# A change to a kernel

A Trainium2 kernel in raw Bass. Each change is traced through the code before it is run; then its result is given, and at the end why.

## The inputs

From the reference program:

~~~python
D_MODEL = 1024
BATCH = 1
SEQ = 1024
DEPTH = 1
D_CONV = D_MODEL
CONV_K = 3
HEAD_DIM = 64
N_HEADS = 16
N_KV_HEADS = 4
GROUP = N_HEADS // N_KV_HEADS
D_ATTN = N_HEADS * HEAD_DIM
D_KV = N_KV_HEADS * HEAD_DIM
WINDOW = 128
BLOCK = 128
ROT_DIM = HEAD_DIM // 4
ROPE_THETA = 500000.0
ATTN_SCALE = 1.0 / math.sqrt(HEAD_DIM)
NEG_INF = -1e30
D_FF = ((8 * D_MODEL // 3 + 255) // 256) * 256
EPS = 1e-5
IN_WIDTHS = (D_CONV, D_CONV, D_CONV, D_ATTN, D_KV, D_KV, D_MODEL, D_MODEL)
N_IN = sum(IN_WIDTHS)
SPLIT_POINTS = tuple(int(v) for v in np.cumsum(IN_WIDTHS)[:-1])
kernel_name = "hybrid_gated_conv_swa_sink_block"
_drawn_inputs = setup_inputs
def setup_inputs(seed: int = 0) -> dict:
    key = jax.random.key(seed)
    ks = jax.random.split(key, 13)
    f32 = jnp.float32
    def w(k, shape, fan_in):
        return jax.random.normal(k, shape, f32) * (fan_in ** -0.5)
    def gain(k, shape):
        return 1.0 + 0.05 * jax.random.normal(k, shape, f32)
    return {
        "x": jax.random.normal(ks[0], (BATCH, SEQ, D_MODEL), f32),
        "g_mix": gain(ks[1], (DEPTH, D_MODEL)),
        "w_in": w(ks[2], (DEPTH, D_MODEL, N_IN), D_MODEL),
        "conv_w": w(ks[3], (DEPTH, CONV_K, D_CONV), CONV_K),
        "attn_sinks": 0.5 * jax.random.normal(ks[4], (DEPTH, N_HEADS), f32),
        "w_conv_out": w(ks[5], (DEPTH, D_CONV, D_MODEL), D_CONV),
        "w_attn_out": w(ks[6], (DEPTH, D_ATTN, D_MODEL), D_ATTN),
        "w_o": w(ks[7], (DEPTH, D_MODEL, D_MODEL), D_MODEL),
        "g_ffn": gain(ks[8], (DEPTH, D_MODEL)),
        "w_gate_up": w(ks[9], (DEPTH, D_MODEL, 2 * D_FF), D_MODEL),
        "w_down": w(ks[10], (DEPTH, D_FF, D_MODEL), D_FF),
        "g_final": gain(ks[11], (D_MODEL,)),
    }
def setup_inputs(seed=0):
    import zlib
    import numpy as np
    out = dict(_drawn_inputs(seed))
    spreads = {}
    factors = {'attn_sinks': 8.0}
    for name, (base, spread) in spreads.items():
        noise = np.random.default_rng([zlib.crc32(name.encode()), seed]).standard_normal(out[name].shape)
        drawn = base * np.exp(spread * noise) if base else spread * noise
        out[name] = __import__('jax').numpy.asarray(drawn.astype(out[name].dtype))
    for name, factor in factors.items():
        out[name] = (out[name] * factor).astype(out[name].dtype)
    return out
~~~

## The kernel

This version passes the check below. Parts that the changes do not touch are left out, as marked.

~~~python
from contextlib import ExitStack, contextmanager
import numpy as np
import concourse.bass as bass
from concourse import mybir
F32 = mybir.dt.float32
F32R = mybir.dt.float32r
U8 = mybir.dt.uint8
ALU = mybir.AluOpType
ACT = mybir.ActivationFunctionType
AX = mybir.AxisListType
P = 128
D = 1024
S = 1024
KT = D // P
HALF = 512
HEAD = 64
# ... lines 17 to 19 left out
PAIRS = N_KV // 2
NB = S // P
UNITS = PAIRS * NB
D_FF = ((8 * D // 3 + 255) // 256) * 256
FT = D_FF // P
CHUNKS = (8, 8, 6)
# ... lines 26 to 31 left out
T_Q = T_K + PAIRS
T_GATE = T_Q + KT
T_CONV = T_GATE + 2 * KT
T_CO = T_CONV + 3 * KT
T_AO = T_CO + KT
T_WO = T_AO + KT
T_UP = []
T_DOWN = []
_t = T_WO + KT
for _f in CHUNKS:
    T_UP.append(_t)
    T_DOWN.append(_t + 2 * _f)
    _t += 2 * _f + KT
TILES = _t
# ... lines 46 to 52 stand in the diff
def by_two(engine, first, last):
    with engine.Fori(0, (last - first) // 2) as i:
        yield i * 2 + first
def block_kernel(nc, x_t, w_stream, gains, conv_w, sinks, out_t, consts, gate_scratch):
    with ExitStack() as ctx:
        def sb(name, shape, dt=F32):
            return ctx.enter_context(nc.sbuf_tensor(name, shape, dt))
        def sem(name):
            return ctx.enter_context(nc.semaphore(name))
        def psum(name, shape):
            return ctx.enter_context(nc.psum_tensor(name, shape, F32))
        w_raw = [sb(f"w_raw{i}", [P, KT * P]) for i in range(2)]
        w_hi = [sb(f"w_hi{i}", [P, KT * P], F32R) for i in range(2)]
        w_lo = [sb(f"w_lo{i}", [P, KT * P], F32R) for i in range(2)]
# ... lines 67 to 70 left out
        rstd = sb("rstd", [P, S])
        rstd_sq = sb("rstd_sq", [P, S])
        work_a = sb("work_a", [P, S])
        work_b_at = nc.sbuf_base
        work_b = sb("work_b", [P, S + 8])
        work_c_at = nc.sbuf_base
        work_c = sb("work_c", [P, S])
# ... lines 78 to 81 left out
        bias_table = sb("bias_table", [P, 2 * UNITS + 1])
        prev_bias = sb("prev_bias", [P, 1])
        zero = sb("zero", [P, 1])
        gain = sb("gain", [P, 3 * KT])
        taps = sb("taps", [P, 3 * KT])
        sink = sb("sink", [P, 2 * UNITS * GROUP])
# ... lines 88 to 118 left out
        c_hi = sb("c_hi", [P, KT, S], F32R)
        c_lo = sb("c_lo", [P, KT, S], F32R)
        ssq_hi = nc.alloc_sbuf_tensor_at("ssq_hi", [P, S], F32R, offset=work_b_at)
        ssq_lo = nc.alloc_sbuf_tensor_at("ssq_lo", [P, S], F32R, offset=work_c_at)
        WD_COLS = CHUNKS[-1] * P
        wd_hi = nc.alloc_sbuf_tensor_at("wd_hi", [P, KT - 2, WD_COLS], F32R, offset=h_at)
        wd_lo = nc.alloc_sbuf_tensor_at("wd_lo", [P, KT - 2, WD_COLS], F32R, offset=h_at + KT * S * 4)
        slot_ps = [psum(f"slot_ps{i}", [P, S]) for i in range(2)]
        scores_ps = psum("scores_ps", [P, S])
        spare_ps = psum("spare_ps", [P, S])
        turn_ps = spare_ps[:, 0:GROUP * P]
        attn_ps = spare_ps[:, GROUP * P:2 * GROUP * P]
        def feature_tile(kt):
            pair, head = kt // GROUP, kt % GROUP
            v = m[:].rearrange("p (a b t q) -> p a b t q", a=PAIRS, b=NB, t=GROUP)
            return v[:, pair, :, head, :]
        def blocks(ap):
            return ap.rearrange("p (b q) -> p b q", b=NB)
        def residual(n):
            return m[:, n * S:(n + 1) * S]
        gains_loaded = sem("gains_loaded")
        consts_loaded = sem("consts_loaded")
        x_loaded = [sem(f"x_loaded{i}") for i in range(len(X_LOADS))]
        raw_loaded = [sem(f"raw_loaded{i}") for i in range(2)]
        table_loaded = sem("table_loaded")
        first_hi = sem("first_hi")
        first_split = sem("first_split")
        raw_hi = sem("raw_hi")
        weights_split = sem("weights_split")
        setup_done = sem("setup_done")
        tile_done = sem("tile_done")
        psum_read = sem("psum_read")
        h_hi_ready = sem("h_hi_ready")
        h_lo_ready = sem("h_lo_ready")
        c_hi_ready = sem("c_hi_ready")
        c_lo_ready = sem("c_lo_ready")
# ... lines 155 to 158 left out
        rms_ready = sem("rms_ready")
# ... lines 160 to 188 left out
        attn_stored = sem("attn_stored")
# ... lines 190 to 196 left out
        silu_tanh = sem("silu_tanh")
        silu_gate = sem("silu_gate")
        ffn_act = sem("ffn_act")
        y_scaled = sem("y_scaled")
        out_dve = sem("out_dve")
        out_pool = sem("out_pool")
# ... lines 203 to 208 stand in the diff
            return p < LAST_PIECE or n >= KT - POOL_OUT
        def pool_scaled_before(p, n):
            return p * KT + (n if p < LAST_PIECE else n - (KT - POOL_OUT))
        def rstd_count(p):
            return 2 + PIECES[p][1] // RECIP
# ... lines 214 to 245 stand in the diff
            with by_two(sp, T_GATE + 4, T_CONV + 4) as t:
                for j in range(2):
                    load_weights(t + j, j, t + (j - 1))
                    sp.wait_ge(gate_tanh, t + (j - (T_GATE + 3)))
                    sp.dma_start(gate_scratch[bass.ds(t + (j - (T_GATE + 4)), 1), :, :].rearrange("a p n -> (a p) n"),
                                 gate_buf[j][:, 0:S]).then_inc(gate_stored[j], 16)
            with by_two(sp, T_CONV + 4, T_CO + 2) as t:
                for j in range(2):
                    load_weights(t + j, j, t + (j - 1))
            for i in range(2):
                sp.wait_ge(gate_stored[i], 16 * KT)
            sp.wait_ge(conv_gated, KT)
            sp.wait_ge(conv_tap, 3 * KT)
            def reload(j, t, n, source, done):
                sp.wait_ge(psum_read, t - 1)
                sp.dma_start(reload_buf[j][:, 0:S], source[bass.ds(n, 1), :, :].rearrange("a p n -> (a p) n")
                             ).then_inc(done[j], 16)
                load_weights(t + 2, j, t + 1)
            with by_two(sp, 0, 2 * KT) as n:
                for j in range(2):
                    reload(j, n + (T_CO + j), n + j, gate_scratch, gate_loaded)
            with by_two(sp, 0, KT) as n:
                for j in range(2):
                    reload(j, n + (T_WO + j), n + j, x_t, x_reloaded)
            with by_two(sp, T_UP[0] + 2, TILES) as t:
                for j in range(2):
                    load_weights(t + j, j, t + (j - 1))
            for p, (a, b) in enumerate(PIECES):
                for n in range(KT):
                    if scaled_by_pool(p, n):
                        sp.wait_ge(out_pool, pool_scaled_before(p, n) + 1)
                    else:
                        sp.wait_ge(out_dve, n + 1)
                    sp.dma_start(out_t[n][:, a:b], residual(n)[:, a:b]).then_inc(out_stored, 16)
            sp.wait_ge(out_stored, 16 * KT * len(PIECES))
        @block.gpsimd
        def _(pool):
            pool.memset(zero[:], 0.0).then_inc(setup_done, 1)
            pool.memset(mean_w[:].bitcast(F32), 1.0 / D).then_inc(setup_done, 1)
# ... lines 285 to 313 stand in the diff
                for i, (lo, whole, hi) in enumerate((
                        (q_lo[par][:], m[:, bass.ds(n * (GROUP * P), GROUP * P)], q_hi[par][:]),
                        (k_lo[par][:], keys[:, bass.ds(n * P, 2 * P)], k_hi[par][:]),
                        (v_by_head[1], v, v_by_head[0]))):
# ... lines 318 to 340 stand in the diff
                for n in range(KT):
                    if scaled_by_pool(p, n):
                        pool.wait_ge(y_scaled, p * KT + n + 1)
                        y = residual(n)[:, a:b]
# ... lines 345 to 376 stand in the diff
                    tile(t + 1, 1, rhs, k_tiles=k_tiles)
            def mean_square(n, pieces=((0, HALF), (HALF, S))):
                pe.wait_ge(ssq_split, 2 * n)
                for a, b in pieces:
                    cols = slice(a, b)
                    nc.tensor.matmul(scores_ps[:, cols], mean_w[:], ssq_hi[:, cols], start=True, stop=False)
                    last = nc.tensor.matmul(scores_ps[:, cols], mean_w[:], ssq_lo[:, cols],
                                            start=False, stop=True)
                last.then_inc(mean_done, 1)
            def turn_values(i):
                pe.wait_ge(psum_read, T_V + i + 1)
# ... lines 388 to 407 stand in the diff
                u = n * 2 + h
                if h == 0:
                    pe.wait_ge(unit_hi, n * 3 + 2)
                    pe.wait_ge(unit_lo, n * 3 + 2)
                if not isinstance(u, int) or u > 0:
                    pe.wait_ge(scores_merged, u)
                rows = slice(h * HEAD, (h + 1) * HEAD)
                for t in range(GROUP):
                    dst = scores_ps[:, t * 2 * P:(t + 1) * 2 * P]
                    q_cols = slice(t * P, (t + 1) * P)
                    for i, (q, k) in enumerate(((q_hi, k_hi), (q_lo, k_hi), (q_hi, k_lo))):
                        last = nc.tensor.matmul(dst, q[par][rows, q_cols], k[par][rows, :],
                                                start=(i == 0), stop=(i == 2))
                last.then_inc(scores_done, 1)
            def turn_probs(u):
                pe.wait_ge(probs_ready, u + 1)
                if not isinstance(u, int) or u > 0:
                    pe.wait_ge(pt_masked, u * 2)
                for t in range(GROUP):
                    last = nc.tensor.transpose(turn_ps[:, t * P:(t + 1) * P], prob[:, t, :], ident[:])
                last.then_inc(probs_turned, 1)
            def weigh_values(par, h, u):
                pe.wait_ge(pt_hi_ready, u * 2 + 2)
                pe.wait_ge(pt_lo_ready, u * 2 + 2)
                if not isinstance(u, int) or u > 0:
                    pe.wait_ge(attn_stored, u)
                n = 0
                for pt_of, v_block in ((0, 1), (1, 0)):
                    v = v_both[par][:, v_block, h].rearrange("p a d -> p (a d)")
                    for p in (pt_hi, pt_lo):
                        last = nc.tensor.matmul(attn_ps, v, p[pt_of][:], start=(n == 0), stop=(n == 3))
                        n += 1
                last.then_inc(pv_done, 1)
            def attention_step(n, par, h, first_unit=False):
                u = n * 2 + h
                if not (first_unit and h == 0):
                    score(n, par, h)
                if not first_unit:
                    if h == 0:
                        pe.wait_ge(unit_hi, n * 3)
                        pe.wait_ge(unit_lo, n * 3)
                    weigh_values(1 - par, h, u - 2)
# ... lines 450 to 461 stand in the diff
            with by_two(pe, 2, UNITS) as n:
                for par in range(2):
                    for h in range(2):
                        attention_step(n + par, par, h)
            pe.wait_ge(unit_hi, 3 * UNITS)
            pe.wait_ge(unit_lo, 3 * UNITS)
            weigh_values(1, 0, 2 * UNITS - 2)
            turn_probs(2 * UNITS - 1)
            tile(T_CONV, 0, H)
            weigh_values(1, 1, 2 * UNITS - 1)
            tile(T_CONV + 1, 1, H)
            tiles(T_CONV + 2, T_CO, H)
            tiles(T_CO, T_AO, C, ready=(c_hi_ready, c_lo_ready, 0))
            tiles(T_AO, T_WO, H, ready=(h_hi_ready, h_lo_ready, KT))
            tiles(T_WO, T_UP[0], C, ready=(c_hi_ready, c_lo_ready, KT))
            c_base = 2 * KT
# ... lines 478 to 485 stand in the diff
                    tiles(T_DOWN[c], T_DOWN[c] + KT, C, k_tiles=width, ready=(c_hi_ready, c_lo_ready, c_base))
                    c_base += width
            def down(i, k_tiles):
                (a, b), n = PIECES[i // KT], i % KT
                hi, lo = (w_hi[n], w_lo[n]) if n < 2 else (wd_hi[:, n - 2, :], wd_lo[:, n - 2, :])
# ... lines 491 to 501 stand in the diff
                    pe.wait_ge(c_lo_ready, c_base + width - 1)
                down(i, range(width - 1))
            pe.wait_ge(c_hi_ready, c_base + width)
            pe.wait_ge(c_lo_ready, c_base + width)
            for i in range(2):
# ... lines 507 to 514 stand in the diff
                    mean_square(2 + p, (PIECES[p - 1],))
            mean_square(3 + LAST_PIECE, (PIECES[-1],))
        @block.scalar
        def _(act):
            def copy(dst, src, done):
                return nc.scalar.activation(dst, src, ACT.Copy).then_inc(done, 1)
            act.wait_ge(setup_done, 5)
            copy(inv_denom[:, 0:1], zero[:], table_loaded)
            act.wait_ge(gains_loaded, 16)
            for k in range(KT):
                act.wait_ge(x_loaded[x_load_of(k)], 16)
                nc.scalar.activation(h_hi[:, k, :], residual(k), ACT.Copy, scale=gain[:, k:k + 1]
                                     ).then_inc(h_hi_ready, 1)
            def rms(n):
# ... lines 529 to 531 left out
                nc.scalar.activation(rstd[:], scores_ps[:], ACT.Sqrt, bias=eps[:]).then_inc(rms_ready, 1)
            for k in range(KT):
                if k >= 2:
                    act.wait_ge(square_added, k - 1)
                nc.scalar.activation(square_buf[k % 2][:, 0:S], residual(k), ACT.Square
                                     ).then_inc(square_ready, 1)
            rms(1)
            for i in range(PAIRS):
                act.wait_ge(v_turned, i + 1)
                copy(values[:, P + i * S:P + (i + 1) * S], scores_ps[:], v_stored)
            def split_qk(n, par):
                copy(q_hi[par][:], m[:, bass.ds(n * (GROUP * P), GROUP * P)], unit_hi)
                copy(k_hi[par][:], keys[:, bass.ds(n * P, 2 * P)], unit_hi)
            def split_v(n, par, first=False):
                if not first:
                    act.wait_ge(pv_done, n * 2 + (-2))
                copy(v_both[par][:, :, :, 0, :].rearrange("p b h d -> p (b h) d"),
                     values[:, bass.ds(n * P, 2 * P)].rearrange("p (x d) -> p x d", d=HEAD), unit_hi)
# ... lines 550 to 569 left out
            def move_lo(u):
                act.wait_ge(pv_done, u + 1)
                if not isinstance(u, int) or u > 0:
                    act.wait_ge(attn_stored, u)
# ... lines 574 to 580 left out
            def gate(n, par, first):
                act.wait_ge(psum_read, n + (T_GATE + 1))
                if not first:
                    act.wait_ge(gate_stored[par], n * 8 + (-8 * par))
# ... lines 585 to 623 left out
            act.wait_ge(tile_done, T_CO)
            act.wait_ge(attn_stored, 2 * UNITS)
# ... lines 626 to 630 left out
            for n in range(KT):
                act.wait_ge(psum_read, T_WO + n + 1)
                nc.scalar.activation(h_hi[:, n, :], residual(n), ACT.Copy, scale=gain[:, KT + n:KT + n + 1]
                                     ).then_inc(h_hi_ready, 1)
                if n:
                    act.wait_ge(square_added, KT + n)
                nc.scalar.activation(work_c[:], residual(n), ACT.Square).then_inc(square_ready, 1)
            rms(2)
            f_base = 0
            for c, width in enumerate(CHUNKS):
                with act.Fori(0, width) as f:
                    act.wait_ge(psum_read, f * 2 + (T_UP[c] + 1))
                    nc.scalar.activation(work_b[:, 0:S], work_a[:], ACT.Tanh, scale=0.5).then_inc(silu_tanh, 1)
                    act.wait_ge(ffn_act, f + (f_base + 1))
                    copy(c_hi[:, bass.ds(f, 1), :].rearrange("p a s -> p (a s)"), work_c[:], c_hi_ready)
                f_base += width
            def final_rms(p):
                a, b = PIECES[p]
                act.wait_ge(mean_done, 3 + p)
                nc.scalar.activation(rstd[:, a:b], scores_ps[:, a:b], ACT.Sqrt, bias=eps[:]
                                     ).then_inc(rms_ready, 1)
            i = 0
            for p, (a, b) in enumerate(PIECES):
                for n in range(KT):
                    act.wait_ge(psum_read, T_DOWN[-1] + i + 1)
# ... lines 656 to 669 left out
        def _(dve):
            V = nc.vector
            def leave_psum(out, in1, t_plus_1, slot, ps=None):
                dve.wait_ge(tile_done, t_plus_1)
                V.tensor_tensor(out, (ps or slot_ps[slot])[:], in1, ALU.mult).then_inc(psum_read, 1)
            def lo_half(out, whole, hi, done):
                return V.tensor_tensor(out, whole, hi.bitcast(F32), ALU.subtract).then_inc(done, 1)
            def add_square(k, n, src):
# ... lines 678 to 680 left out
                else:
                    dve.wait_ge(square_added, n * KT + k)
                    V.tensor_tensor(rstd_sq[:], rstd_sq[:], src, ALU.add).then_inc(square_added, 1)
            def norm(n):
# ... lines 685 to 687 left out
                dve.wait_ge(rms_ready, n)
                V.reciprocal(rstd[:], rstd[:]).then_inc(rstd_ready, 1)
# ... lines 690 to 693 left out
            for k in range(KT):
                dve.wait_ge(x_loaded[x_load_of(k)], 16)
                dve.wait_ge(h_hi_ready, k + 1)
                V.scalar_tensor_tensor(h_lo[:, k, :], residual(k), gain[:, k:k + 1],
                                       h_hi[:, k, :].bitcast(F32), ALU.mult, ALU.subtract
                                       ).then_inc(h_lo_ready, 1)
# ... lines 700 to 703 left out
            lo_half(ssq_lo[:], rstd_sq[:], ssq_hi[:], ssq_split)
            dve.wait_ge(consts_loaded, 16 * N_CONSTS)
            V.tensor_copy(take_cur[:].rearrange("p (t k) -> p t k", t=GROUP),
                          prob[:, 0, :].unsqueeze(1).to_broadcast([P, GROUP, P])).then_inc(mask_ready, 1)
            V.tensor_copy(prev_bias[:], bias_table[:, 0:1]).then_inc(bias_set, 1)
            norm(1)
            for i in range(PAIRS):
                leave_psum(v_feature[i][:], rstd[:], T_V + i + 1, i % 2)
            V.tensor_tensor(rstd_sq[:], rstd[:], rstd[:], ALU.mult).then_inc(rstd_sq_ready, 1)
            swap = [i ^ (ROT // 2) if i < ROT else i for i in range(32)]
            def rope(i, t_plus_1, slot, dst, first=False, ps=None):
                leave_psum(work_a[:], rstd[:], t_plus_1, slot, ps)
                if not first:
                    dve.wait_ge(roped, i)
                dve.wait_ge(psum_read, t_plus_1)
                V.stream_shuffle(work_b[:, 0:S], work_a[:], swap).then_inc(swapped, 1)
                V.tensor_tensor(work_c[:], work_a[:], rope_cos[:], ALU.mult).then_inc(cos_part, 1)
                dve.wait_ge(swapped, i + 1)
                V.tensor_tensor(work_b[:, 0:S], work_b[:, 0:S], rope_sin[:], ALU.mult).then_inc(sin_part, 1)
                dve.wait_ge(cos_part, i + 1)
                dve.wait_ge(sin_part, i + 1)
                c, b = work_c[:], work_b[:, 0:S]
                if len(dst.shape) == 3:
                    c, b = blocks(c), blocks(b)
# ... lines 728 to 734 stand in the diff
                rope_q(i)
            dve.wait_ge(mask_ready, 1)
            def begin_softmax(u):
                dve.wait_ge(prev_copied, u + 1)
                V.tensor_scalar(prev_bias[:], bias_table[:, bass.ds(u + 1, 1)], 1.0, None, ALU.mult
                                ).then_inc(bias_set, 1)
                by_head = scores_ps[:].rearrange("p (t w k) -> p t w k", t=GROUP, w=2)
# ... lines 742 to 746 left out
                V.scalar_tensor_tensor(top[:], row_max[:], SCALE, sink[:, bass.ds(u * GROUP, GROUP)],
                                       ALU.mult, ALU.max).then_inc(top_ready, 1)
                dve.wait_ge(top_ready, u + 1)
                V.tensor_scalar(neg_max[:], top[:], -1.0, None, ALU.mult).then_inc(shift_ready, 1)
                V.tensor_tensor(sink_arg[:], sink[:, bass.ds(u * GROUP, GROUP)], top[:], ALU.subtract
                                ).then_inc(sink_arg_ready, 1)
            def end_softmax(u):
                dve.wait_ge(exp_done, u * (GROUP + 1) + (GROUP + 1))
                V.tensor_tensor(denom[:], exp_sum[:], sink_exp[:], ALU.add).then_inc(denom_ready, 1)
# ... lines 756 to 758 left out
                V.tensor_tensor(prob[:], prob[:], inv_denom[:].unsqueeze(2).to_broadcast([P, GROUP, P]),
                                ALU.mult).then_inc(probs_ready, 1)
            def mask_probs(u, first=False):
# ... lines 762 to 765 left out
                V.tensor_tensor(pt_cur[:], by_head, keep_cur[:].unsqueeze(1).to_broadcast([P, GROUP, P]),
                                ALU.mult).then_inc(pt_masked, 1)
                dve.wait_ge(pt_masked, u * 2 + 1)
                V.tensor_tensor(pt_prev[:], by_head, pt_cur[:], ALU.subtract).then_inc(pt_masked, 1)
# ... lines 770 to 773 left out
            def store_attention(n, h, u):
                rows = slice(h * HEAD, (h + 1) * HEAD)
                dve.wait_ge(pv_done, u + 1)
                dve.wait_ge(lo_moved, u + 1)
                V.tensor_tensor(m[rows, bass.ds(n * (GROUP * P), GROUP * P)], attn_ps[0:HEAD, :],
                                of_lo[0:HEAD, :], ALU.add).then_inc(attn_stored, 1)
# ... lines 780 to 807 left out
            last = 2 * UNITS - 1
# ... lines 809 to 814 left out
            dve.wait_ge(gate_tanh, UNITS)
# ... lines 816 to 818 left out
            def conv(f, slot):
                t = f * 3 + T_CONV
                leave_psum(work_a[:], rstd_sq[:], t + 1, slot)
                dve.wait_ge(psum_read, t + 1)
                leave_psum(padded[:, 2:S + 2], work_a[:], t + 2, 1 - slot)
                dve.wait_ge(psum_read, t + 2)
                tap = lambda j: taps[:, bass.ds(f * 3 + j, 1)]
                V.tensor_scalar(work_c[:], padded[:, 2:S + 2], tap(2), None, ALU.mult).then_inc(conv_tap, 1)
                for j in (1, 0):
                    dve.wait_ge(conv_tap, f * 3 + (2 - j))
                    V.scalar_tensor_tensor(work_c[:], padded[:, j:S + j], tap(j), work_c[:],
                                           ALU.mult, ALU.add).then_inc(conv_tap, 1)
                leave_psum(work_a[:], rstd[:], t + 3, slot)
                dve.wait_ge(psum_read, t + 3)
                dve.wait_ge(conv_tap, f * 3 + 3)
                V.tensor_tensor(work_c[:], work_c[:], work_a[:], ALU.mult).then_inc(conv_gated, 1)
                dve.wait_ge(c_hi_ready, f + 1)
                lo_half(c_lo[:, bass.ds(f, 1), :].rearrange("p a s -> p (a s)"), work_c[:],
                        c_hi[:, bass.ds(f, 1), :].rearrange("p a s -> p (a s)"), c_lo_ready)
                dve.wait_ge(c_lo_ready, f + 1)
# ... lines 839 to 842 left out
            for n in range(KT):
                dve.wait_ge(h_hi_ready, KT + n + 1)
                lo_half(blocks(h_lo[:, n, :]), feature_tile(n), blocks(h_hi[:, n, :]), h_lo_ready)
            for n in range(KT):
                dve.wait_ge(gate_loaded[n % 2], 16 * (n // 2 + 1))
                dve.wait_ge(tile_done, T_CO + n + 1)
                dve.wait_ge(h_lo_ready, 2 * KT)
                V.scalar_tensor_tensor(feature_tile(n), blocks(reload_buf[n % 2][:, 0:S]), 1.0,
                                       blocks(slot_ps[n % 2][:]), ALU.add, ALU.mult).then_inc(psum_read, 1)
            for n in range(KT):
                g = KT + n
                dve.wait_ge(gate_loaded[g % 2], 16 * (g // 2 + 1))
                dve.wait_ge(tile_done, T_AO + n + 1)
                dve.wait_ge(c_lo_ready, KT + n)
                V.scalar_tensor_tensor(work_c[:], reload_buf[g % 2][:, 0:S], 1.0, slot_ps[n % 2][:],
                                       ALU.add, ALU.mult).then_inc(psum_read, 1)
                dve.wait_ge(psum_read, T_AO + n + 1)
                V.tensor_tensor(blocks(work_c[:]), blocks(work_c[:]), feature_tile(n), ALU.add
                                ).then_inc(branches_added, 1)
                dve.wait_ge(c_hi_ready, KT + n + 1)
                lo_half(c_lo[:, n, :], work_c[:], c_hi[:, n, :], c_lo_ready)
            for n in range(KT):
                dve.wait_ge(x_reloaded[n % 2], 16 * (n // 2 + 1))
                dve.wait_ge(tile_done, T_WO + n + 1)
                dve.wait_ge(branches_added, KT)
                V.scalar_tensor_tensor(residual(n), slot_ps[n % 2][:], 0.5, reload_buf[n % 2][:, 0:S],
                                       ALU.mult, ALU.add).then_inc(psum_read, 1)
                dve.wait_ge(h_hi_ready, 2 * KT + n + 1)
                dve.wait_ge(psum_read, T_WO + n + 1)
                V.scalar_tensor_tensor(h_lo[:, n, :], residual(n), gain[:, KT + n:KT + n + 1],
                                       h_hi[:, n, :].bitcast(F32), ALU.mult, ALU.subtract
                                       ).then_inc(h_lo_ready, 1)
# ... lines 875 to 898 stand in the diff
                    with by_two(dve, 0, KT) as n:
                        for j in range(2):
                            dve.wait_ge(tile_done, n + (T_DOWN[c] + j + 1))
                            acc = m[:, bass.ds(n * S + j * S, S)]
                            V.scalar_tensor_tensor(acc, slot_ps[j][:], 0.5, acc, ALU.mult, ALU.add
                                                   ).then_inc(psum_read, 1)
            def final_rstd(p, a):
                dve.wait_ge(rms_ready, 3 + p)
                V.reciprocal(rstd[:, a:a + RECIP], rstd[:, a:a + RECIP]).then_inc(rstd_ready, 1)
            i = 0
# ... lines 909 to 915 stand in the diff
                        V.tensor_copy(rstd_sq[:, a:b], final_square(i, b - a)).then_inc(square_added, 1)
                    else:
                        dve.wait_ge(square_added, 2 * KT + i)
                        V.tensor_tensor(rstd_sq[:, a:b], rstd_sq[:, a:b], final_square(i, b - a), ALU.add
                                        ).then_inc(square_added, 1)
                    if p > 0:
# ... lines 922 to 926 left out
                lo_half(ssq_lo[:, a:b], rstd_sq[:, a:b], ssq_hi[:, a:b], ssq_split)
# ... lines 928 to 931 left out
            for n in range(KT - POOL_OUT):
                dve.wait_ge(y_scaled, LAST_PIECE * KT + n + 1)
                y = residual(n)[:, a:b]
                V.tensor_tensor(y, y, rstd[:, a:b], ALU.mult).then_inc(out_dve, 1)
def shape_constants():
# ... lines 937 to 940 left out
    bias_table = np.zeros((P, 2 * UNITS + 1), f32)
# ... lines 942 to 951 left out
def pack_weights(w_in, w_conv_out, w_attn_out, w_o, w_gate_up, w_down):
    def cols(w, first, n):
# ... lines 954 to 961 left out
    parts = [cols(w_in, v, PAIRS), cols(w_in, k, PAIRS), cols(w_in[:, q:q + D][:, features], 0, KT),
# ... lines 963 to 965 left out
    for width in CHUNKS:
# ... lines 967 to 1003 left out
~~~

## The check

Each version is built for the chip and then run in the instruction-level simulator with its race detector on. The run must end, and the outputs must be finite and agree with the reference within bounds. A version can fail by a data race, a semaphore race, a deadlock, NaN or inf, wrong values, a read of memory that it has not written, or a refusal by the build. The simulator fills memory that was never written with NaN and refuses most reads of bytes that still belong to an earlier tile.

## Change 1, to the kernel above

~~~diff
--- before.py
+++ after.py
@@ -46,7 +46,7 @@
 assert sum(CHUNKS) == FT and TILES % 2 == 0
 PIECES = ((0, 512), (512, 768), (768, 1024))
 RECIP = 256
-X_LOADS = ((0, 1), (1, 2), (2, 4), (4, 6), (6, 8))
+X_LOADS = ((0, 1), (1, 2), (2, 3), (3, 4), (4, 6), (6, 8))
 def x_load_of(k):
     return next(i for i, (a, b) in enumerate(X_LOADS) if a <= k < b)
 @contextmanager
@@ -203,6 +203,7 @@
         out_stored = sem("out_stored")
         N_CONSTS = len(consts) + 2
         FIRST_PARTS = 4
+        FIRST_COLS = KT * P // FIRST_PARTS
         POOL_OUT = 3
         LAST_PIECE = len(PIECES) - 1
         def scaled_by_pool(p, n):
@@ -214,32 +215,42 @@
         gate_buf = [work_b, work_c]
         square_buf = [work_a, work_b]
         reload_buf = [work_a, work_b]
+        final_ps = slot_ps + [spare_ps]
         def final_square(i, width):
             return work_a[:, i % 2 * HALF:i % 2 * HALF + width]
         block = ctx.enter_context(nc.Block())
         @block.sync
         def _(sp):
-            def load_weights(t_expr, slot, count, first=False):
-                if not first:
-                    sp.wait_ge(weights_split, count - 1)
+            def load_weights(t_expr, slot, count):
+                if count is not None:
+                    sp.wait_ge(weights_split, count - 2)
                 sp.dma_start(w_raw[slot][:], w_stream[bass.ds(t_expr, 1), :, :].rearrange("a p n -> (a p) n")
                              ).then_inc(raw_loaded[slot], 16)
+            def load_x(i):
+                a, b = X_LOADS[i]
+                sp.dma_start(m[:, a * S:b * S].rearrange("p (k s) -> p k s", s=S),
+                             x_t[a:b].rearrange("k p s -> p k s")).then_inc(x_loaded[i], 16)
+            def load_first_weights(t, cols):
+                sp.dma_start(w_raw[t][:, cols], w_stream[t][:, cols]).then_inc(raw_loaded[t], 16)
             sp.dma_start(gain[:], gains).then_inc(gains_loaded, 16)
-            sp.dma_start(residual(0), x_t[0]).then_inc(x_loaded[0], 16)
-            load_weights(0, 0, 0, first=True)
-            for i, (a, b) in enumerate(X_LOADS[1:]):
-                sp.dma_start(m[:, a * S:b * S].rearrange("p (k s) -> p k s", s=S),
-                             x_t[a:b].rearrange("k p s -> p k s")).then_inc(x_loaded[i + 1], 16)
-            load_weights(1, 1, 0, first=True)
+            load_first_weights(0, slice(0, FIRST_COLS))
+            load_x(0)
+            load_first_weights(1, slice(0, FIRST_COLS))
+            load_x(1)
+            load_x(2)
+            load_first_weights(0, slice(FIRST_COLS, KT * P))
+            load_first_weights(1, slice(FIRST_COLS, KT * P))
+            for i in range(3, len(X_LOADS)):
+                load_x(i)
             sp.wait_ge(x_loaded[-1], 16)
             for dst, src in ((taps, conv_w), (sink, sinks), (ident, consts["ident"]),
                              (keep_cur, consts["keep_cur"]),
                              (prob[:, 0, :], consts["take_cur"]), (bias_table, consts["bias_table"]),
                              (rope_cos, consts["rope_cos"]), (rope_sin, consts["rope_sin"])):
                 sp.dma_start(dst[:], src).then_inc(consts_loaded, 16)
-            sp.wait_ge(first_split, FIRST_PARTS)
-            load_weights(2, 0, 0, first=True)
-            load_weights(3, 1, 2)
+            for t in (2, 3):
+                sp.wait_ge(first_split, 2 * (FIRST_PARTS - 1) + t - 1)
+                load_weights(t, t % 2, None)
             with by_two(sp, 4, T_GATE + 4) as t:
                 for j in range(2):
                     load_weights(t + j, j, t + (j - 1))
@@ -285,29 +296,26 @@
             pool.memset(eps[:], EPS).then_inc(setup_done, 1)
             pool.memset(keys[:, 0:P], 0.0).then_inc(setup_done, 1)
             pool.memset(values[:, 0:P], 0.0).then_inc(setup_done, 1)
-            def split(slot, loads, t_plus_1, first):
-                pool.wait_ge(raw_loaded[slot], loads)
-                if not first:
-                    pool.wait_ge(tile_done, t_plus_1 - 2)
-                nc.gpsimd.tensor_tensor(w_hi[slot][:], w_raw[slot][:], zero[:].to_broadcast([P, KT * P]),
-                                        ALU.add).then_inc(raw_hi, 1)
-                pool.wait_ge(raw_hi, t_plus_1 - 1)
-                nc.gpsimd.tensor_tensor(w_lo[slot][:], w_raw[slot][:], w_hi[slot][:].bitcast(F32),
-                                        ALU.subtract).then_inc(weights_split, 1)
+            def split(slot, loads, t_plus_1, cols=KT * P):
+                pool.wait_ge(raw_loaded[slot], loads + 16)
+                pool.wait_ge(tile_done, t_plus_1 - 2)
+                hi, lo, raw = w_hi[slot][:, 0:cols], w_lo[slot][:, 0:cols], w_raw[slot][:, 0:cols]
+                nc.gpsimd.tensor_tensor(hi, raw, zero[:].to_broadcast([P, cols]), ALU.add).then_inc(raw_hi, 1)
+                pool.wait_ge(raw_hi, t_plus_1 - 2)
+                nc.gpsimd.tensor_tensor(lo, raw, hi.bitcast(F32), ALU.subtract).then_inc(weights_split, 1)
             pool.wait_ge(setup_done, 1)
-            pool.wait_ge(raw_loaded[0], 16)
-            cols = KT * P // FIRST_PARTS
             for i in range(FIRST_PARTS):
-                part = slice(i * cols, (i + 1) * cols)
-                nc.gpsimd.tensor_tensor(w_hi[0][:, part], w_raw[0][:, part], zero[:].to_broadcast([P, cols]),
-                                        ALU.add).then_inc(first_hi, 1)
-                pool.wait_ge(first_hi, i + 1)
-                nc.gpsimd.tensor_tensor(w_lo[0][:, part], w_raw[0][:, part], w_hi[0][:, part].bitcast(F32),
-                                        ALU.subtract).then_inc(first_split, 1)
-            split(1, 16, 2, True)
+                for t in range(2):
+                    pool.wait_ge(raw_loaded[t], 16 if i == 0 else 32)
+                    part = slice(i * FIRST_COLS, (i + 1) * FIRST_COLS)
+                    hi, lo, raw = w_hi[t][:, part], w_lo[t][:, part], w_raw[t][:, part]
+                    nc.gpsimd.tensor_tensor(hi, raw, zero[:].to_broadcast([P, FIRST_COLS]),
+                                            ALU.add).then_inc(first_hi, 1)
+                    pool.wait_ge(first_hi, 2 * i + t + 1)
+                    nc.gpsimd.tensor_tensor(lo, raw, hi.bitcast(F32), ALU.subtract).then_inc(first_split, 1)
             with pool.Fori(1, T_GATE // 2) as i:
                 for j in range(2):
-                    split(j, i * 16 + 16, i * 2 + (j + 1), False)
+                    split(j, i * 16 + 16, i * 2 + (j + 1))
             def split_unit(n, par):
                 v = values[:, bass.ds(n * P, 2 * P)].rearrange("p (x d) -> p x d", d=HEAD)
                 v_by_head = [v_both[par][:, :, :, i, :].rearrange("p b h d -> p (b h) d") for i in range(2)]
@@ -318,23 +326,25 @@
                     pool.wait_ge(unit_hi, n * 3 + (i + 1))
                     nc.gpsimd.tensor_tensor(lo, whole, hi.bitcast(F32), ALU.subtract).then_inc(unit_lo, 1)
             split_unit(0, 0)
-            split(0, 8 * T_GATE + 16, T_GATE + 1, False)
+            split(0, 8 * T_GATE + 16, T_GATE + 1)
             with by_two(pool, 0, UNITS - 2) as n:
                 for j in range(2):
-                    split(1 - j, n * 8 + (8 * T_GATE + 16 * (j + 1)), n + (T_GATE + j + 2), False)
+                    split(1 - j, n * 8 + (8 * T_GATE + 16 * (j + 1)), n + (T_GATE + j + 2))
                     split_unit(n + (j + 1), 1 - j)
-            split(1, 8 * (T_CONV - 2) + 16, T_CONV, False)
+            split(1, 8 * (T_CONV - 2) + 16, T_CONV)
             split_unit(UNITS - 1, 1)
-            with pool.Fori(T_CONV // 2, T_DOWN[-1] // 2 + 1) as i:
+            with pool.Fori(T_CONV // 2, T_DOWN[-1] // 2) as i:
                 for j in range(2):
-                    split(j, i * 16 + 16, i * 2 + (j + 1), False)
+                    split(j, i * 16 + 16, i * 2 + (j + 1))
+            for j in range(2):
+                split(j, 8 * T_DOWN[-1] + 16, T_DOWN[-1] + j + 1, cols=WD_COLS)
             pool.wait_ge(tile_done, T_DOWN[-1])
             for n in range(2, KT):
                 t = T_DOWN[-1] + n
                 hi, lo, raw = wd_hi[:, n - 2, :], wd_lo[:, n - 2, :], w_raw[t % 2][:, 0:WD_COLS]
-                pool.wait_ge(raw_loaded[t % 2], 16 * (t // 2 + 1))
+                pool.wait_ge(raw_loaded[t % 2], 16 * (t // 2 + 2))
                 nc.gpsimd.tensor_tensor(hi, raw, zero[:].to_broadcast([P, WD_COLS]), ALU.add).then_inc(raw_hi, 1)
-                pool.wait_ge(raw_hi, t)
+                pool.wait_ge(raw_hi, t - 1)
                 nc.gpsimd.tensor_tensor(lo, raw, hi.bitcast(F32), ALU.subtract).then_inc(weights_split, 1)
             for p, (a, b) in enumerate(PIECES):
                 pool.wait_ge(rstd_ready, rstd_count(p))
@@ -345,32 +355,30 @@
                         nc.gpsimd.tensor_tensor(y, y, rstd[:, a:b], ALU.mult).then_inc(out_pool, 1)
         @block.tensor
         def _(pe):
-            def product(slot, rhs_hi, rhs_lo, k_tiles=KT, halves=(0, 1), ready=None, between=None,
-                        ps=None, parts=None):
+            def k_step(ps, slot, rhs, k, start, stop, halves=(0, 1), ready=None):
+                for i, (w, r) in enumerate(((w_hi, rhs[0]), (w_lo, rhs[0]), (w_hi, rhs[1]))):
+                    if ready is not None and i != 1:
+                        pe.wait_ge(ready[i // 2], ready[2] + k + 1)
+                    for s in halves:
+                        cols = slice(s * HALF, (s + 1) * HALF)
+                        last = nc.tensor.matmul(ps[:, cols], w[slot][:, k * P:(k + 1) * P],
+                                                r[:, k, cols], start=(start and i == 0),
+                                                stop=(stop and i == 2))
+                return last
+            def product(slot, rhs, k_tiles=KT, halves=(0, 1), ready=None, between=None, ps=None):
                 ps = slot_ps[slot] if ps is None else ps
-                last = None
                 for k in range(k_tiles):
-                    if parts is not None and k % parts[1] == 0:
-                        pe.wait_ge(parts[0], k // parts[1] + 1)
-                    for i, (w, r) in enumerate(((w_hi, rhs_hi), (w_hi, rhs_lo), (w_lo, rhs_hi))):
-                        if ready is not None and i < 2:
-                            pe.wait_ge(ready[i], ready[2] + k + 1)
-                        for s in halves:
-                            cols = slice(s * HALF, (s + 1) * HALF)
-                            last = nc.tensor.matmul(ps[:, cols], w[slot][:, k * P:(k + 1) * P],
-                                                    r[:, k, cols], start=(k == 0 and i == 0),
-                                                    stop=(k == k_tiles - 1 and i == 2))
-                    if between is not None and between[0] == k:
-                        between[1]()
+                    last = k_step(ps, slot, rhs, k, k == 0, k == k_tiles - 1, halves, ready)
+                    if between is not None and k in between:
+                        between[k]()
                 return last
             def slot_free(t_minus_1):
                 pe.wait_ge(psum_read, t_minus_1)
             def tile(t, slot, rhs, **how):
-                if not isinstance(t, int) or t > 0:
-                    pe.wait_ge(weights_split, t)
-                if not isinstance(t, int) or t >= 3:
+                pe.wait_ge(weights_split, t + (-1))
+                if "ps" not in how:
                     slot_free(t + (-1))
-                product(slot, *rhs, **how).then_inc(tile_done, 1)
+                product(slot, rhs, **how).then_inc(tile_done, 1)
             def tiles(first, last, rhs, k_tiles=KT, ready=None):
                 with by_two(pe, first, last) as t:
                     tile(t, 0, rhs, k_tiles=k_tiles, ready=ready)
@@ -388,20 +396,27 @@
                 if i:
                     pe.wait_ge(v_stored, i)
                 else:
-                    pe.wait_ge(rms_ready, 1)
+                    pe.wait_ge(psum_read, 4)
                 for b in range(NB):
                     last = nc.tensor.transpose(scores_ps[:, b * P:(b + 1) * P],
                                                v_feature[i][:, b * P:(b + 1) * P], ident[:])
                 last.then_inc(v_turned, 1)
             H = (h_hi, h_lo)
             C = (c_hi, c_lo)
-            tile(0, 0, H, ready=(h_hi_ready, h_lo_ready, 0), parts=(first_split, KT // FIRST_PARTS))
-            tile(1, 1, H)
-            tile(2, 0, H, ps=spare_ps, between=(0, lambda: mean_square(1)))
-            tile(3, 1, H)
+            for k in range(KT):
+                for t in range(2):
+                    if k % (KT // FIRST_PARTS) == 0:
+                        pe.wait_ge(first_split, k // (KT // FIRST_PARTS) * 2 + t + 1)
+                    last = k_step(slot_ps[t], t, H, k, k == 0, k == KT - 1,
+                                  ready=(h_hi_ready, h_lo_ready, 0) if t == 0 else None)
+                    if k == KT - 1:
+                        last.then_inc(tile_done, 1)
+            tile(2, 0, H, ps=spare_ps, between={3: lambda: mean_square(1)})
+            pe.wait_ge(rms_ready, 1)
+            tile(3, 1, H, ps=scores_ps)
+            tile(4, 0, H)
             pe.wait_ge(consts_loaded, 16 * N_CONSTS)
-            tile(4, 0, H, between=(4, lambda: turn_values(0)))
-            tile(5, 1, H, between=(4, lambda: turn_values(1)))
+            tile(5, 1, H, between={0: lambda: turn_values(0), 4: lambda: turn_values(1)})
             tiles(6, T_GATE - 2, H)
             tile(T_GATE - 2, 0, H)
             def score(n, par, h):
@@ -450,12 +465,12 @@
                 if not (first_unit and h == 0):
                     turn_probs(u - 1)
                 if h == 0:
-                    pe.wait_ge(weights_split, n + T_GATE)
+                    pe.wait_ge(weights_split, n + (T_GATE - 1))
                     slot_free(n + (T_GATE - 1))
-                done = product(par, *H, halves=(h,))
+                done = product(par, H, halves=(h,))
                 if h == 1:
                     done.then_inc(tile_done, 1)
-            tile(T_GATE - 1, 1, H, between=(3, lambda: score(0, 0, 0)))
+            tile(T_GATE - 1, 1, H, between={3: lambda: score(0, 0, 0)})
             for n in range(2):
                 for h in range(2):
                     attention_step(n, n, h, first_unit=(n == 0))
@@ -478,8 +493,11 @@
             for c, width in enumerate(CHUNKS):
                 if c == 0:
                     tile(T_UP[0], 0, H, ready=(h_hi_ready, h_lo_ready, 2 * KT))
-                    tile(T_UP[0] + 1, 1, H, between=(3, lambda: mean_square(2)))
-                    tiles(T_UP[0] + 2, T_DOWN[0], H)
+                    tile(T_UP[0] + 1, 1, H, between={3: lambda: mean_square(2)})
+                    pe.wait_ge(attn_stored, 2 * UNITS)
+                    tile(T_UP[0] + 2, 0, H, ps=spare_ps)
+                    tile(T_UP[0] + 3, 1, H)
+                    tiles(T_UP[0] + 4, T_DOWN[0], H)
                 else:
                     tiles(T_UP[c], T_DOWN[c], H)
                 if c < len(CHUNKS) - 1:
@@ -491,11 +509,11 @@
                 for k in k_tiles:
                     rows = slice(k * P, (k + 1) * P)
                     for j, (w, c) in enumerate(((hi, c_hi), (hi, c_lo), (lo, c_hi))):
-                        last = nc.tensor.matmul(slot_ps[i % 2][:, a:b], w[:, rows], c[:, k, a:b],
+                        last = nc.tensor.matmul(final_ps[i % 3][:, a:b], w[:, rows], c[:, k, a:b],
                                                 start=(k == 0 and j == 0), stop=(k == width - 1 and j == 2))
                 return last
             for i in range(2):
-                pe.wait_ge(weights_split, T_DOWN[-1] + i)
+                pe.wait_ge(weights_split, T_DOWN[-1] + i - 1)
                 slot_free(T_DOWN[-1] + i - 1)
                 if i == 0:
                     pe.wait_ge(c_hi_ready, c_base + width - 1)
@@ -507,8 +525,8 @@
                 down(i, (width - 1,)).then_inc(tile_done, 1)
             for i in range(2, KT * len(PIECES)):
                 if i < KT:
-                    pe.wait_ge(weights_split, T_DOWN[-1] + i)
-                slot_free(T_DOWN[-1] + i - 1)
+                    pe.wait_ge(weights_split, T_DOWN[-1] + i - 1)
+                pe.wait_ge(psum_read, T_DOWN[-1] + i - 2)
                 down(i, range(width)).then_inc(tile_done, 1)
                 p, n = i // KT, i % KT
                 if p > 0 and n == 1:
@@ -728,7 +746,7 @@
                 V.tensor_tensor(dst, c, b, ALU.add).then_inc(roped, 1)
             for i in range(PAIRS):
                 rope(i, T_K + i + 1, i % 2, keys[:, P + i * S:P + (i + 1) * S], first=(i == 0),
-                     ps=spare_ps if i == 0 else None)
+                     ps=(spare_ps, scores_ps)[i])
             def rope_q(i):
                 rope(PAIRS + i, T_Q + i + 1, i % 2, feature_tile(i))
             for i in range(KT - 1):
@@ -875,24 +893,29 @@
                 add_square(n, 1, work_c[:])
             dve.wait_ge(square_added, 2 * KT)
             norm(2)
+            def ffn(c, f, f_base, gate_ps=None):
+                t = f * 2 + T_UP[c]
+                leave_psum(work_a[:], rstd[:], t + 1, 0, gate_ps)
+                dve.wait_ge(psum_read, t + 1)
+                dve.wait_ge(silu_tanh, f + (f_base + 1))
+                V.scalar_tensor_tensor(work_c[:], work_b[:, 0:S], 1.0, work_a[:], ALU.add, ALU.mult
+                                       ).then_inc(silu_gate, 1)
+                dve.wait_ge(silu_gate, f + (f_base + 1))
+                leave_psum(work_a[:], rstd[:], t + 2, 1)
+                dve.wait_ge(psum_read, t + 2)
+                V.tensor_tensor(work_c[:], work_c[:], work_a[:], ALU.mult).then_inc(ffn_act, 1)
+                dve.wait_ge(ffn_act, f + (f_base + 1))
+                dve.wait_ge(c_hi_ready, f + (2 * KT + f_base + 1))
+                lo_half(c_lo[:, bass.ds(f, 1), :].rearrange("p a s -> p (a s)"), work_c[:],
+                        c_hi[:, bass.ds(f, 1), :].rearrange("p a s -> p (a s)"), c_lo_ready)
+                dve.wait_ge(c_lo_ready, f + (2 * KT + f_base + 1))
             f_base = 0
             for c, width in enumerate(CHUNKS):
-                with dve.Fori(0, width) as f:
-                    t = f * 2 + T_UP[c]
-                    leave_psum(work_a[:], rstd[:], t + 1, 0)
-                    dve.wait_ge(psum_read, t + 1)
-                    dve.wait_ge(silu_tanh, f + (f_base + 1))
-                    V.scalar_tensor_tensor(work_c[:], work_b[:, 0:S], 1.0, work_a[:], ALU.add, ALU.mult
-                                           ).then_inc(silu_gate, 1)
-                    dve.wait_ge(silu_gate, f + (f_base + 1))
-                    leave_psum(work_a[:], rstd[:], t + 2, 1)
-                    dve.wait_ge(psum_read, t + 2)
-                    V.tensor_tensor(work_c[:], work_c[:], work_a[:], ALU.mult).then_inc(ffn_act, 1)
-                    dve.wait_ge(ffn_act, f + (f_base + 1))
-                    dve.wait_ge(c_hi_ready, f + (2 * KT + f_base + 1))
-                    lo_half(c_lo[:, bass.ds(f, 1), :].rearrange("p a s -> p (a s)"), work_c[:],
-                            c_hi[:, bass.ds(f, 1), :].rearrange("p a s -> p (a s)"), c_lo_ready)
-                    dve.wait_ge(c_lo_ready, f + (2 * KT + f_base + 1))
+                peeled = 2 if c == 0 else 0
+                for f in range(peeled):
+                    ffn(c, f, f_base, gate_ps=(None, spare_ps)[f])
+                with dve.Fori(peeled, width) as f:
+                    ffn(c, f, f_base)
                 f_base += width
                 final = c == len(CHUNKS) - 1
                 if not final:
@@ -909,7 +932,7 @@
             for p, (a, b) in enumerate(PIECES):
                 for n in range(KT):
                     dve.wait_ge(tile_done, T_DOWN[-1] + i + 1)
-                    V.scalar_tensor_tensor(residual(n)[:, a:b], slot_ps[i % 2][:, a:b], 0.5,
+                    V.scalar_tensor_tensor(residual(n)[:, a:b], final_ps[i % 3][:, a:b], 0.5,
                                            residual(n)[:, a:b], ALU.mult, ALU.add).then_inc(psum_read, 1)
                     dve.wait_ge(square_ready, 2 * KT + i + 1)
                     if n == 0:
~~~

### Trace

1. Hunks in order.
- `X_LOADS` goes from five entries to six, so `x_loaded` has six semaphores.
- `FIRST_COLS = 256` and `final_ps` (two slots plus `spare_ps`) are added.
- SP splits each of weight tiles 0 and 1 into two DMAs on `raw_loaded[t]`. `load_weights` waits for `count - 2`.
- Pool's `split` gets `loads + 16`, lower `raw_hi` targets and a `cols` argument. The first parts now cover both tiles.
- PE gets `k_step`, interleaves tiles 0 and 1, puts tile 3 in `scores_ps`, makes `between` a dict and uses new weight counts.
- Tile 78 goes to `spare_ps`; the final tiles rotate over three PSUM tensors.
- DVE gets `rope` from `scores_ps`, `ffn` with two peeled trips and `final_ps` reads.

2. Constants. The printed lines with T_V = 0 and T_K = 2 (as `rope` and `turn_values` use them) give T_Q 4, T_GATE 12, T_CONV 28, T_CO 52, T_AO 60, T_WO 68, T_UP[0] 76, T_DOWN[-1] 136, TILES 144. The definitions of T_V and T_K are left out.

3. `weights_split`. Tiles 0 and 1 now count on `first_split`, so tile t ≥ 2 brings `weights_split` to t-1. `tile` waits for t-1, which agrees. A load of tile t passes count t-1 and waits for t-3, the split of tile t-2: at t = 4 it waits for 1, tile 2. `reload` loads t+2 with count t+1 and waits for t-1, the split of tile t. All three places agree.

4. `first_split`. The order is part 0 tile 0 = 1, part 0 tile 1 = 2, up to part 3 tile 0 = 7 and part 3 tile 1 = 8. SP waits for 7 before tile 2 and for 8 before tile 3. PE at k = 0 waits for 1 and 2; at k = 6 for 7 and 8. Each part has 256 columns, two k tiles. This closes.

5. `raw_loaded` totals. Two first DMAs bring a slot to 32; tile 2 brings it to 48. `split(0, 1*16+16)` waits for 48. Tile 12 waits for 112 + 16 = 128 = 16·7 + 16. Tile 136 waits for 1104 + 16 = 1120 = 16·69 + 16. Tile 138 waits for 16·71 = 1136. The totals are right.

6. Are the intermediate values of `raw_loaded` also sound? SP issues `load_first_weights(0, slice(0, FIRST_COLS))`, `load_x(0)`, the first part of tile 1, two x loads, then `load_first_weights(0, slice(FIRST_COLS, KT * P))` and the same for tile 1. No `sp.wait_ge` stands between them. Both DMAs of slot 0 do `.then_inc(raw_loaded[t], 16)` on the same semaphore, and both can be in flight.
Pool runs `pool.wait_ge(raw_loaded[t], 16 if i == 0 else 32)`. At i = 0 the wait wants 16 out of an eventual 32. The Trainium skill (DMA: Bandwidth & Descriptors) states that a DMA's 16 increments come from engines that finish independently, and that two in-flight DMAs sharing a semaphore can fill the count before the first has landed. It also says that completion is not FIFO per issuing engine.
So value 16 can be, say, 12 from the first DMA and 4 from the second. The wait does not identify the DMA that wrote columns 0 to 255. Does another wait cover it? Pool's only earlier wait is `setup_done` 1, which says nothing of DMA. Nothing closes this; tile 1 has the same shape.

7. Was such a wait present before? Previously one load per slot was issued, and the next waited for the split that had waited for it. `x_loaded` has one semaphore per load; `consts_loaded` and `out_stored` are awaited at the full total. The intermediate wait with two increments outstanding is new.

8. Tiles 2 to 5. Tile 2 goes to unused `spare_ps`; `mean_square(1)` writes `scores_ps` at k = 3. Tile 3 writes `scores_ps` after `rms_ready` 1, the ACT read. `turn_values(0)` writes it after `psum_read` 4, which is `rope(1)`, the fourth read. `turn_values(1)` waits for `v_stored` 1. Tile 4 waits for `psum_read` 3, tile 5 for 4. DVE reaches tile 2's read through `norm(1)`, which needs only tile 2's k = 3 point, so no cycle forms.

9. `k_step` order is hi·hi, lo·hi, hi·lo. `ready[i // 2]` gives the hi semaphore at i = 0 and the lo one at i = 2. Start and stop fall on i = 0 and i = 2. The interleaved tiles 0 and 1 are in different banks, so neither clears the other's bits. Tile 1 follows tile 0's ready waits in PE order. `tile_done` reaches 1 for tile 0 and 2 for tile 1, as Pool's `t_plus_1 - 2` expects.

10. FFN peel. Tile 78 writes `spare_ps` after `attn_stored` 32. Tile 79 waits for 78, the read of tile 77 in slot 1; tile 80 waits for 79. DVE trip f = 1 reads `spare_ps` for t = 78 and slot 1 for 79. `Fori(2, 8)` continues from t = 80 in slot 0.

11. Final tiles. i = 2 waits for `psum_read` 136 and writes `spare_ps`, free since tile 78. i = 3 waits for 137, the read of i = 0 in slot 0. i = 23 waits for 157, the read of i = 20, which is 136 + 21. DVE reads `final_ps[i % 3]` likewise. `WD_COLS` is 768, six k tiles, which covers `width` 6. The `raw_hi` target t-1 at t = 138 is 137 and matches the count. Lines 656 to 669 of the ACT block are left out.

12. Weighing. Counts, banks and loops close. The one fault is step 6: Pool's wait for 16 on a semaphore that two unordered DMAs increment. It stands at the start of every run, so the race check is expected to meet it first; stale or NaN columns would be a consequence. The remaining doubt is whether the checker treats same-queue DMAs as ordered; the skill denies that order. The forecast is a semaphore race.

Verdict before the run: it fails with a semaphore race (chance of passing: 24 in 100).

### Result

The version failed with a semaphore race.

~~~text
SemaphoreRace: Pool (I-360) waits for semaphore $108 raw_loaded0 >= 16, which can be met by SP (I-57) (incremented it to 16) and also by SP (I-62) (incremented it to 32): on hardware the wait may pass after either.
~~~

## Trying a fix

Step 6 found this fault. I-57 and I-62 are SP's two unordered slot 0 loads, whose increments take `raw_loaded0` to 16 and 32; I-360 is Pool's wait for 16. Slot 1 has the same slip. Each first part needs its own semaphore, so later `raw_loaded` targets drop by 16.

~~~diff
--- before.py
+++ after.py
@@ -141,4 +141,5 @@
         x_loaded = [sem(f"x_loaded{i}") for i in range(len(X_LOADS))]
         raw_loaded = [sem(f"raw_loaded{i}") for i in range(2)]
+        first_loaded = [sem(f"first_loaded{i}") for i in range(2)]
         table_loaded = sem("table_loaded")
         first_hi = sem("first_hi")
@@ -231,14 +232,14 @@
                 sp.dma_start(m[:, a * S:b * S].rearrange("p (k s) -> p k s", s=S),
                              x_t[a:b].rearrange("k p s -> p k s")).then_inc(x_loaded[i], 16)
-            def load_first_weights(t, cols):
-                sp.dma_start(w_raw[t][:, cols], w_stream[t][:, cols]).then_inc(raw_loaded[t], 16)
+            def load_first_weights(t, cols, done):
+                sp.dma_start(w_raw[t][:, cols], w_stream[t][:, cols]).then_inc(done[t], 16)
             sp.dma_start(gain[:], gains).then_inc(gains_loaded, 16)
-            load_first_weights(0, slice(0, FIRST_COLS))
+            load_first_weights(0, slice(0, FIRST_COLS), first_loaded)
             load_x(0)
-            load_first_weights(1, slice(0, FIRST_COLS))
+            load_first_weights(1, slice(0, FIRST_COLS), first_loaded)
             load_x(1)
             load_x(2)
-            load_first_weights(0, slice(FIRST_COLS, KT * P))
-            load_first_weights(1, slice(FIRST_COLS, KT * P))
+            load_first_weights(0, slice(FIRST_COLS, KT * P), raw_loaded)
+            load_first_weights(1, slice(FIRST_COLS, KT * P), raw_loaded)
             for i in range(3, len(X_LOADS)):
                 load_x(i)
@@ -298,5 +299,5 @@
             pool.memset(values[:, 0:P], 0.0).then_inc(setup_done, 1)
             def split(slot, loads, t_plus_1, cols=KT * P):
-                pool.wait_ge(raw_loaded[slot], loads + 16)
+                pool.wait_ge(raw_loaded[slot], loads)
                 pool.wait_ge(tile_done, t_plus_1 - 2)
                 hi, lo, raw = w_hi[slot][:, 0:cols], w_lo[slot][:, 0:cols], w_raw[slot][:, 0:cols]
@@ -307,5 +308,5 @@
             for i in range(FIRST_PARTS):
                 for t in range(2):
-                    pool.wait_ge(raw_loaded[t], 16 if i == 0 else 32)
+                    pool.wait_ge((first_loaded if i == 0 else raw_loaded)[t], 16)
                     part = slice(i * FIRST_COLS, (i + 1) * FIRST_COLS)
                     hi, lo, raw = w_hi[t][:, part], w_lo[t][:, part], w_raw[t][:, part]
@@ -343,5 +344,5 @@
                 t = T_DOWN[-1] + n
                 hi, lo, raw = wd_hi[:, n - 2, :], wd_lo[:, n - 2, :], w_raw[t % 2][:, 0:WD_COLS]
-                pool.wait_ge(raw_loaded[t % 2], 16 * (t // 2 + 2))
+                pool.wait_ge(raw_loaded[t % 2], 16 * (t // 2 + 1))
                 nc.gpsimd.tensor_tensor(hi, raw, zero[:].to_broadcast([P, WD_COLS]), ALU.add).then_inc(raw_hi, 1)
                 pool.wait_ge(raw_hi, t - 1)
~~~

Each `first_loaded` semaphore has one DMA. In `raw_loaded`, the remainder brings 16, and the next load of the slot waits for `first_split` 7 or 8, after Pool's last wait for 16. Tile 2 then needs 32, tile 136 needs 1104 and tile 138 needs 1120, as the lowered targets ask. Two more semaphores are used. The main doubt is a second fault behind the first, in the PSUM rotation or in left-out lines; the printed counts close. Chance of passing: 85 in 100.

The patched version passed the check.

The run confirms that the separate `first_loaded` count removes the race and that the lowered `raw_loaded` targets close; the patched version was not run on a chip. It tested both slots together, so neither is proven alone. The patch cures the fault: Pool's first trip waits for the DMA it needs. Both loads of a slot may still be in flight together.

## Why change 1 failed

The deciding rule is the message's, and the Trainium skill's page on DMA gives it too: engines finish independently, so a later DMA's early increments can fill the count. A chip would be harmed: Pool could split columns 0 to 255 before they land (not run). In the original kernel each slot had one load, and the next one waited for the split of the tile in that slot.

The trace in hindsight. The forecast was right, and step 6 decided it. Its split of 12 and 4 is one illustration, not a run. The result settles step 12's doubt, since the checker does not take these two DMAs issued by SP as ordered. The pass of the patched version supports the bank and count checks of steps 8 to 11 in the simulator only. Step 5's totals hold for the version with change 1; in the patched version each is 16 lower. Step 2 rested on the left-out definitions of T_V and T_K, and step 11 left ACT's omitted lines unjudged.

To carry over. When one load is split into two DMAs so that work can begin on the first part, check whether the second DMA also increments the semaphore of the early wait. If it does, it must be ordered after that wait or after the first DMA's completion; if it is ordered after neither, the intermediate count identifies neither DMA, and the first part needs its own semaphore or such an order.
